# Reordering of the attention score matmuls with a per-bank release semaphore, and of the first-trip gate work on VectorE

A Trainium2 kernel in raw Bass, reviewed for correctness before it was run.

## The reference

~~~python
import jax, jax.numpy as jnp
from jax import lax
import numpy as np
D_MODEL = 1024
BATCH = 1
SEQ = 512
DEPTH = 1
DEC_BATCH = 8
DEC_SEQ = 1
PAST_LEN = 2048
PAGE_SIZE = 128
ATT_HEADS = 8
ATT_HEAD_DIM = 64
ATT_WIDTH = ATT_HEADS * ATT_HEAD_DIM
MOBA_BLOCK = 256
MOBA_TOPK = 3
ATT_QUERY_CHUNK = 64
M_HEADS = 4
M_WIDTH = D_MODEL
M_V_DIM = M_WIDTH // M_HEADS
M_QK_DIM = M_V_DIM // 2
M_QK_WIDTH = M_HEADS * M_QK_DIM
M_CONV = 4
M_CHUNK = 64
NORM_EPS = 1e-6
NEG_SCORE = -1e30
COLUMN_WIDTHS = (ATT_WIDTH, ATT_WIDTH, ATT_WIDTH, ATT_WIDTH, 2 * M_QK_WIDTH, M_WIDTH, M_WIDTH, M_WIDTH,
                 2 * M_HEADS, D_MODEL, D_MODEL)
kernel_name = "moba_mlstm_gated_parallel_decoder_step"
F32 = jnp.float32
def rms_norm(x, g):
    xf = x.astype(F32)
    y = xf * lax.rsqrt(jnp.mean(xf * xf, axis=-1, keepdims=True) + NORM_EPS)
    return (y * g.astype(F32)).astype(x.dtype)
def split_columns(z):
    parts, start = [], 0
    for w in COLUMN_WIDTHS:
        parts.append(z[..., start:start + w])
        start += w
    return parts
def moba_rows(q, k_means, t, ksel):
    j = t // MOBA_BLOCK
    nb = k_means.shape[2]
    s = jnp.einsum('bhqd,bhnd->bhqn', q.astype(F32), k_means)
    past = jnp.arange(nb, dtype=jnp.int32)[None, :] < j[:, None]
    s = jnp.where(past, s, NEG_SCORE)
    _, idx = lax.top_k(s, ksel)
    own = jnp.broadcast_to(j[:, None], idx.shape[:-1] + (1,)).astype(idx.dtype)
    blocks = jnp.concatenate([idx, own], axis=-1)
    block_ok = jnp.concatenate([idx < j[:, None], jnp.ones(own.shape, bool)], axis=-1)
    pos = blocks[..., None] * MOBA_BLOCK + jnp.arange(MOBA_BLOCK, dtype=jnp.int32)
    valid = block_ok[..., None] & (pos <= t[:, None, None])
    shp = pos.shape[:3] + (-1,)
    return pos.reshape(shp), valid.reshape(shp)
def block_attend(q, k_rows, v_rows, valid):
    s = jnp.einsum('bhqd,bhqrd->bhqr', q, k_rows).astype(F32) * (ATT_HEAD_DIM ** -0.5)
    p = jax.nn.softmax(jnp.where(valid, s, NEG_SCORE), axis=-1)
    return jnp.einsum('bhqr,bhqrd->bhqd', p.astype(v_rows.dtype), v_rows)
def moba_prompt(q, k, v):
    B, S = q.shape[:2]
    qh, kh, vh = (t.transpose(0, 2, 1, 3) for t in (q, k, v))
    nb = -(-S // MOBA_BLOCK)
    pad = nb * MOBA_BLOCK - S
    k_means = jnp.pad(kh.astype(F32), ((0, 0), (0, 0), (0, pad), (0, 0)))
    k_means = k_means.reshape(B, ATT_HEADS, nb, MOBA_BLOCK, ATT_HEAD_DIM).sum(3) / MOBA_BLOCK
    ksel = min(MOBA_TOPK, max(nb - 1, 1))
    qc = ATT_QUERY_CHUNK if S % ATT_QUERY_CHUNK == 0 else S
    nqc = S // qc
    q_chunks = jnp.moveaxis(qh.reshape(B, ATT_HEADS, nqc, qc, ATT_HEAD_DIM), 2, 0)
    t_chunks = jnp.arange(S, dtype=jnp.int32).reshape(nqc, qc)
    gather = jax.vmap(jax.vmap(lambda src, idx: src[idx]))
    def body(inp):
        q_blk, t = inp
        pos, valid = moba_rows(q_blk, k_means, t, ksel)
        pos = jnp.clip(pos, 0, S - 1)
        return block_attend(q_blk, gather(kh, pos), gather(vh, pos), valid)
    out = lax.map(body, (q_chunks, t_chunks))
    out = jnp.moveaxis(out, 0, 2).reshape(B, ATT_HEADS, S, ATT_HEAD_DIM)
    return out.transpose(0, 2, 1, 3).reshape(B, S, ATT_WIDTH)
def rows_from_cache(pool, layer, new, page_table, pos):
    DB, Qn, H = new.shape[:3]
    P = page_table.shape[1] * PAGE_SIZE
    b_idx = jnp.arange(DB, dtype=jnp.int32)[:, None, None, None]
    h_idx = jnp.arange(H, dtype=jnp.int32)[None, :, None, None]
    pp = jnp.clip(pos, 0, P - 1)
    page = page_table[b_idx, pp // PAGE_SIZE]
    past = pool[layer, page, pp % PAGE_SIZE, h_idx]
    fresh = new[b_idx, jnp.clip(pos - P, 0, Qn - 1), h_idx]
    return jnp.where((pos < P)[..., None], past, fresh.astype(past.dtype))
def moba_sample(q, k, v, cache_k, cache_v, page_table, layer):
    DB, Qn = q.shape[:2]
    n_pages = page_table.shape[1]
    P = n_pages * PAGE_SIZE
    nb = -(-(P + Qn) // MOBA_BLOCK)
    ksel = min(MOBA_TOPK, max(nb - 1, 1))
    page_sums = cache_k[layer, page_table].astype(F32).sum(2)
    page_block = jnp.arange(n_pages, dtype=jnp.int32) * PAGE_SIZE // MOBA_BLOCK
    t = P + jnp.arange(Qn, dtype=jnp.int32)
    sums = (jax.ops.segment_sum(jnp.moveaxis(page_sums, 1, 0), page_block, num_segments=nb)
            + jax.ops.segment_sum(jnp.moveaxis(k.astype(F32), 1, 0), t // MOBA_BLOCK, num_segments=nb))
    k_means = jnp.transpose(sums / MOBA_BLOCK, (1, 2, 0, 3))
    qh = q.transpose(0, 2, 1, 3)
    pos, valid = moba_rows(qh, k_means, t, ksel)
    k_rows = rows_from_cache(cache_k, layer, k, page_table, pos)
    v_rows = rows_from_cache(cache_v, layer, v, page_table, pos)
    out = block_attend(qh, k_rows.astype(qh.dtype), v_rows, valid)
    return out.transpose(0, 2, 1, 3).reshape(DB, Qn, ATT_WIDTH).astype(q.dtype)
def mlstm_cell(q, k, v, i_pre, f_pre, C0, n0, m0):
    B, H, L = q.shape[:3]
    lc = M_CHUNK if L % M_CHUNK == 0 else L
    nc = L // lc
    def chunks(a):
        return jnp.moveaxis(a.reshape((B, H, nc, lc) + a.shape[3:]), 2, 0)
    causal = jnp.tril(jnp.ones((lc, lc), bool))
    logf = jax.nn.log_sigmoid(f_pre)
    def step(carry, inp):
        C, n, m = carry
        qc, kc, vc, ic, lfc = inp
        b = jnp.cumsum(lfc, axis=-1)
        d = jnp.where(causal, b[..., :, None] - b[..., None, :] + ic[..., None, :], -jnp.inf)
        inter = b + m[..., None]
        m_t = jnp.maximum(inter, d.max(-1))
        w = jnp.exp(d - m_t[..., None])
        a = jnp.exp(inter - m_t)
        s = jnp.einsum('bhtd,bhsd->bhts', qc, kc) * w
        num = a[..., None] * jnp.einsum('bhvd,bhtd->bhtv', C, qc) + jnp.einsum('bhts,bhsv->bhtv', s, vc)
        den = a * jnp.einsum('bhd,bhtd->bht', n, qc) + s.sum(-1)
        h = num / jnp.maximum(jnp.abs(den), jnp.exp(-m_t))[..., None]
        g = b[..., -1:] - b + ic
        m_new = jnp.maximum(b[..., -1] + m, g.max(-1))
        ws = jnp.exp(g - m_new[..., None])
        a_end = jnp.exp(b[..., -1] + m - m_new)
        C_new = a_end[..., None, None] * C + jnp.einsum('bhs,bhsv,bhsd->bhvd', ws, vc, kc)
        n_new = a_end[..., None] * n + jnp.einsum('bhs,bhsd->bhd', ws, kc)
        return (C_new, n_new, m_new), h
    (C, n, m), h = lax.scan(step, (C0, n0, m0),
                            (chunks(q), chunks(k), chunks(v), chunks(i_pre), chunks(logf)))
    h = jnp.moveaxis(h, 0, 2).reshape(B, H, L, M_V_DIM)
    return h, C, n, m
def mlstm_branch(qk_pre, v, o_pre, if_pre, conv_buf, C0, n0, m0, w_conv, b_conv, m_norm_g):
    B, L, ch = qk_pre.shape
    xp = jnp.concatenate([conv_buf.astype(qk_pre.dtype), qk_pre], axis=1)
    qk = lax.conv_general_dilated(xp, w_conv.astype(xp.dtype)[:, None, :], (1,), 'VALID',
                                  dimension_numbers=('NWC', 'WIO', 'NWC'), feature_group_count=ch)
    qk = jax.nn.silu(qk + b_conv.astype(qk.dtype))
    q, k = jnp.split(qk, 2, axis=-1)
    def to_heads(a, d):
        return a.reshape(B, L, M_HEADS, d).transpose(0, 2, 1, 3).astype(F32)
    qh = to_heads(q, M_QK_DIM)
    kh = to_heads(k, M_QK_DIM) * (M_QK_DIM ** -0.5)
    vh = to_heads(v, M_V_DIM)
    gates = if_pre.transpose(0, 2, 1)
    h, C, n, m = mlstm_cell(qh, kh, vh, gates[:, :M_HEADS], gates[:, M_HEADS:],
                            C0.astype(F32), n0.astype(F32), m0.astype(F32))
    h = h.transpose(0, 2, 1, 3)
    h = h * lax.rsqrt(jnp.mean(h * h, axis=-1, keepdims=True) + NORM_EPS)
    h = h * m_norm_g.astype(F32).reshape(M_HEADS, M_V_DIM)
    h = h.reshape(B, L, M_WIDTH) * jax.nn.sigmoid(o_pre.astype(F32))
    return h.astype(v.dtype), xp[:, -(M_CONV - 1):], C, n, m
def layer(x, c, attend, conv_buf, C0, n0, m0, w_ada, b_ada, norm_g, w_in, b_if, w_conv, b_conv,
          m_norm_g, w_att, w_mlstm, w_out):
    B, L, _ = x.shape
    mod = jax.nn.silu(c) @ w_ada + b_ada
    shift, scale, gate = jnp.split(mod, 3, axis=-1)
    h = rms_norm(x, norm_g) * (1 + scale[:, None]) + shift[:, None]
    aq, ak, av, az, mqk, mv, mo, mz, mif, ga, gm = split_columns(h @ w_in)
    def att_heads(a):
        return a.reshape(B, L, ATT_HEADS, ATT_HEAD_DIM)
    k_rows, v_rows = att_heads(ak), att_heads(av)
    ya = attend(att_heads(aq), k_rows, v_rows)
    ym, conv_new, C, n, m = mlstm_branch(mqk, mv, mo, mif.astype(F32) + b_if.astype(F32), conv_buf,
                                         C0, n0, m0, w_conv, b_conv, m_norm_g)
    ya = (ya * jax.nn.silu(az)) @ w_att
    ym = (ym * jax.nn.silu(mz)) @ w_mlstm
    u = jax.nn.sigmoid(ga) * ya + jax.nn.sigmoid(gm) * ym
    y = x + gate[:, None] * (u @ w_out)
    return y, k_rows, v_rows, C, n, m, conv_new
def setup_inputs(seed: int = 0) -> dict:
    key = jax.random.key(seed)
    ks = jax.random.split(key, 24)
    n_pages = PAST_LEN // PAGE_SIZE
    n_phys = (DEC_BATCH * n_pages * 5) // 4
    d_in = sum(COLUMN_WIDTHS)
    def nrm(k, shape, s=1.0):
        return s * jax.random.normal(k, shape, F32)
    page_table = jax.random.permutation(ks[0], n_phys)[:DEC_BATCH * n_pages]
    page_table = page_table.reshape(DEC_BATCH, n_pages).astype(jnp.int32)
    b_if = jnp.concatenate([nrm(ks[1], (DEPTH, M_HEADS), 0.1),
                            jnp.linspace(3.0, 6.0, M_HEADS, dtype=F32)[None] + nrm(ks[2], (DEPTH, M_HEADS), 0.1)],
                           axis=-1)
    return {
        "x_prompt": nrm(ks[3], (BATCH, SEQ, D_MODEL)),
        "x_sample": nrm(ks[4], (DEC_BATCH, DEC_SEQ, D_MODEL)),
        "cache_k": nrm(ks[5], (DEPTH, n_phys, PAGE_SIZE, ATT_HEADS, ATT_HEAD_DIM)),
        "cache_v": nrm(ks[6], (DEPTH, n_phys, PAGE_SIZE, ATT_HEADS, ATT_HEAD_DIM)),
        "state_C": nrm(ks[7], (DEPTH, DEC_BATCH, M_HEADS, M_V_DIM, M_QK_DIM)),
        "state_n": nrm(ks[8], (DEPTH, DEC_BATCH, M_HEADS, M_QK_DIM)),
        "state_m": nrm(ks[9], (DEPTH, DEC_BATCH, M_HEADS), 0.5),
        "state_conv": nrm(ks[10], (DEPTH, DEC_BATCH, M_CONV - 1, 2 * M_QK_WIDTH)),
        "page_table": page_table,
        "c_prompt": nrm(ks[11], (BATCH, D_MODEL)),
        "c_sample": nrm(ks[12], (DEC_BATCH, D_MODEL)),
        "w_ada": nrm(ks[13], (DEPTH, D_MODEL, 3 * D_MODEL), 0.5 * D_MODEL ** -0.5),
        "b_ada": nrm(ks[14], (DEPTH, 3 * D_MODEL), 0.02),
        "norm_g": 1.0 + nrm(ks[15], (DEPTH, D_MODEL), 0.05),
        "w_in": nrm(ks[16], (DEPTH, D_MODEL, d_in), D_MODEL ** -0.5),
        "b_if": b_if,
        "w_conv": nrm(ks[17], (DEPTH, M_CONV, 2 * M_QK_WIDTH), M_CONV ** -0.5),
        "b_conv": nrm(ks[18], (DEPTH, 2 * M_QK_WIDTH), 0.02),
        "m_norm_g": 1.0 + nrm(ks[19], (DEPTH, M_WIDTH), 0.05),
        "w_att": nrm(ks[20], (DEPTH, ATT_WIDTH, D_MODEL), ATT_WIDTH ** -0.5),
        "w_mlstm": nrm(ks[21], (DEPTH, M_WIDTH, D_MODEL), M_WIDTH ** -0.5),
        "w_out": nrm(ks[22], (DEPTH, D_MODEL, D_MODEL), D_MODEL ** -0.5),
        "final_g": 1.0 + nrm(ks[23], (D_MODEL,), 0.05),
    }
def reference(x_prompt, x_sample, cache_k, cache_v, state_C, state_n, state_m, state_conv, page_table,
              c_prompt, c_sample, w_ada, b_ada, norm_g, w_in, b_if, w_conv, b_conv, m_norm_g,
              w_att, w_mlstm, w_out, final_g):
    B = x_prompt.shape[0]
    xp, xs = x_prompt, x_sample
    outs_p, outs_s = [], []
    for l in range(DEPTH):
        w = (w_ada[l], b_ada[l], norm_g[l], w_in[l], b_if[l], w_conv[l], b_conv[l], m_norm_g[l],
             w_att[l], w_mlstm[l], w_out[l])
        conv0 = jnp.zeros((B, M_CONV - 1, 2 * M_QK_WIDTH), xp.dtype)
        C0 = jnp.zeros((B, M_HEADS, M_V_DIM, M_QK_DIM), F32)
        n0 = jnp.zeros((B, M_HEADS, M_QK_DIM), F32)
        m0 = jnp.zeros((B, M_HEADS), F32)
        xp, *st_p = layer(xp, c_prompt, moba_prompt, conv0, C0, n0, m0, *w)
        attend_s = lambda q, k, v, l=l: moba_sample(q, k, v, cache_k, cache_v, page_table, l)
        xs, *st_s = layer(xs, c_sample, attend_s, state_conv[l], state_C[l], state_n[l], state_m[l], *w)
        outs_p.append(st_p)
        outs_s.append(st_s)
    k_p, v_p, C_p, n_p, m_p, conv_p = [jnp.stack([o[i] for o in outs_p]) for i in range(6)]
    k_s, v_s, C_s, n_s, m_s, conv_s = [jnp.stack([o[i] for o in outs_s]) for i in range(6)]
    y_prompt = rms_norm(xp, final_g)
    y_sample = rms_norm(xs, final_g)
    return (y_prompt, y_sample, k_p, v_p, C_p, n_p, m_p, conv_p, k_s, v_s, C_s, n_s, m_s, conv_s)
_drawn_inputs = setup_inputs
def setup_inputs(seed=0):
    import zlib
    import numpy as np
    out = dict(_drawn_inputs(seed))
    spreads = {}
    factors = {'cache_k': 8.0, 'cache_v': 8.0, 'm_norm_g': 8.0}
    for name, (base, spread) in spreads.items():
        noise = np.random.default_rng([zlib.crc32(name.encode()), seed]).standard_normal(out[name].shape)
        drawn = base * np.exp(spread * noise) if base else spread * noise
        out[name] = __import__('jax').numpy.asarray(drawn.astype(out[name].dtype))
    for name, factor in factors.items():
        out[name] = (out[name] * factor).astype(out[name].dtype)
    return out
~~~

## The kernel before

This version passed the check below.

Parts that the change does not touch are left out, as marked.

~~~python
from contextlib import ExitStack
import concourse.bass as bass
from concourse import mybir
ALU = mybir.AluOpType
ACT = mybir.ActivationFunctionType
F32 = mybir.dt.float32
F32R = mybir.dt.float32r
I32 = mybir.dt.int32
AX = mybir.AxisListType.X
P = 128
D = 1024
KT = D // P
T = 512
TT = T // P
B = 8
NT = T + B
HALF = NT // 2
AH, DH = 8, 64
AW = AH * DH
PAIRS = AW // P
MH, MQ, MV = 4, 128, 256
PAGE, PAGES = 128, 16
NBLK = 8
TOPK = 3
EPS = 1e-6
NEG = -1e30
SCALE = DH ** -0.5
KSCALE = MQ ** -0.5
CQ, CK, CV, CZ = 0, 512, 1024, 1536
CMQK, CMV, CMO, CMZ = 2048, 3072, 4096, 5120
CIF, CGA, CGM = 6144, 6152, 7176
T_ATT, T_ML = 0, 16
T_GATE = T_ML + 32
T_WA = T_GATE + 16
T_WM = T_WA + 8
T_OUT = T_WM + 8
T_ALL = T_OUT + 8
STEP_PAGES = 4
KV_SLOTS = 4
V_G, V_MG, V_BC, V_WC, V_BA = 0, 8, 16, 24, 56
V_ROWS = V_BA + 24
# ... lines 42 to 54 left out
def decoder_step(nc, I, O):
# ... lines 56 to 68 left out
    with ExitStack() as ctx:
        names = set()
        def sb(name, shape, dt=F32):
            return ctx.enter_context(nc.sbuf_tensor("sb_" + name, shape, dt))
        def sem(name):
            assert name not in names
            names.add(name)
            return ctx.enter_context(nc.semaphore(name))
        ps = ctx.enter_context(nc.psum_tensor("ps", [P, 8, 512], F32))
# ... lines 78 to 100 left out
        with nc.sbuf_tensor("sb_gated", [P, 6240], F32) as gated:
# ... lines 102 to 109 left out
        with nc.sbuf_tensor("sb_arenaA", [P, 10240], F32) as arenaA:
# ... lines 111 to 118 left out
        with nc.sbuf_tensor("sb_kqr", [B, 2304], F32R) as kqr:
# ... lines 120 to 123 left out
        with nc.sbuf_tensor("sb_arenaB", [P, 11900], F32) as arenaB:
# ... lines 125 to 185 left out
        G = sb("G", [P, 5, 2 * MH])
# ... lines 187 to 196 left out
        MR = sb("MR", [MH, T])
# ... lines 198 to 220 left out
        cvT = sb("cvT", [P, KT, B])
        vS = sb("vS", [P, KT, B])
        wsc = sb("wsc", [P, TT])
        dl = sb("dl", [P, 4, TT])
        ssm = sb("ssm", [P, TT])
        kqN = sb("kqN", [B, 2 * AW])
        ksN = kqN[:, :].rearrange("p (a n) -> p a n", a=2)
        nN = qsN[:, :].rearrange("p (h n) -> p h n", h=MH)
        nT = scr[0:B, 0:512].rearrange("p (h n) -> p h n", h=MH)
        dS = sb("dS", [B, 3, MH])
        abc = sb("abc", [P, B, 2 * MH])
        rbc = sb("rbc", [P, B, MH])
        dgS = sb("dgS", [B, B, 2 * MH])
        Cq = sb("Cq", [P, KT, B])
        sqS = sb("sqS", [P, KT, B])
        rmsS = sb("rmsS", [P, MH, B])
        ld_c, ld_vec, ld_small, ld_x, ld_xs = (sem(n) for n in ("ld_c", "ld_vec", "ld_small", "ld_x", "ld_xs"))
        ld_st, ld_n, ld_fin, ld_xo = (sem(n) for n in ("ld_st", "ld_n", "ld_fin", "ld_xo"))
        ld_ada = [sem(f"ld_ada{i}") for i in range(2)]
        ld_w = [sem(f"ld_w{i}") for i in range(4)]
        ld_page = [sem(f"ld_page{i}") for i in range(KV_SLOTS)]
        ld_C = [sem(f"ld_C{i}") for i in range(2)]
        hi_done = sem("hi_done")
        lo_done = sem("lo_done")
        z_done = sem("z_done")
        z_free = sem("z_free")
        page_free = [sem(f"page_free{i}") for i in range(KV_SLOTS)]
        pool_mult = sem("pool_mult")
        consts, id_rdy, ss_set, c_silu, t_c, c_T, t_vec, v_col = (
            sem(n) for n in ("consts", "id_rdy", "ss_set", "c_silu", "t_c", "c_T", "t_vec", "v_col"))
        ada_used, ada_ev, t_mod, mod_rdy, x_sq, x_var, x_std, x_nrm = (
            sem(n) for n in ("ada_used", "ada_ev", "t_mod", "mod_rdy", "x_sq", "x_var", "x_std", "x_nrm"))
        t_x, h_rdy, h_hi, h_lo, q_mm, q_ev, if_hi, if_lo = (
            sem(n) for n in ("t_x", "h_rdy", "h_hi", "h_lo", "q_mm", "q_ev", "if_hi", "if_lo"))
        gt_mm, gt_ev, g_mm, g_dve, g_act, g_pe, t_st, st_ev = (
            sem(n) for n in ("gt_mm", "gt_ev", "g_mm", "g_dve", "g_act", "g_pe", "t_st", "st_ev"))
        selc_rdy, qbc_mm, qbc_rdy, qk_done, smx, sexp, pnorm, pt_mm, pt_ev = (
            sem(n) for n in ("selc_rdy", "qbc_mm", "qbc_rdy", "qk_done", "smx", "sexp", "pnorm", "pt_mm", "pt_ev"))
        kn_mm, kn_ev, vn_mm, vn_ev, pv_done, ya_done = (
            sem(n) for n in ("kn_mm", "kn_ev", "vn_mm", "vn_ev", "pv_done", "ya_done"))
        sel_pe, sel_dve, sel_act, mx_read = sem("sel_pe"), sem("sel_dve"), sem("sel_act"), sem("mx_read")
        vsum_rdy, ys_mm, ys_ev, selm_rdy, mb_mm, w_exp, w_rdy, mlast_rdy, wsc_rdy = (
            sem(n) for n in ("vsum_rdy", "ys_mm", "ys_ev", "selm_rdy", "mb_mm", "w_exp", "w_rdy", "mlast_rdy", "wsc_rdy"))
        cv_rdy, sg_rdy, qk_rdy, st_mm, vt_mm, vt_ev, mpt_rdy, kt_mm, kw_rdy = (
            sem(n) for n in ("cv_rdy", "sg_rdy", "qk_rdy", "st_mm", "vt_mm", "vt_ev", "mpt_rdy", "kt_mm", "kw_rdy"))
        pv_mm, hn_ev, rs1_rdy, rs2_rdy, hn_rdy, cc_mm, c_ev, ht_mm, ym_done, v_one = (
            sem(n) for n in ("pv_mm", "hn_ev", "rs1_rdy", "rs2_rdy", "hn_rdy", "cc_mm", "c_ev", "ht_mm", "ym_done", "v_one"))
        sam_pe, sam_dve, sam_act, abc_rdy = sem("sam_pe"), sem("sam_dve"), sem("sam_act"), sem("abc_rdy")
        selg_rdy, kq_mm, cw_rdy, c_used, kq_used, cnew_rdy = (
            sem(n) for n in ("selg_rdy", "kq_mm", "cw_rdy", "c_used", "kq_used", "cnew_rdy"))
        fin_pe, fin_dve, fin_act, ya_rdy, ya_hi, ym_hi, ya_lo, ym_lo = (
            sem(n) for n in ("fin_pe", "fin_dve", "fin_act", "ya_rdy", "ya_hi", "ym_hi", "ya_lo", "ym_lo"))
        uu_rdy, u_hi, u_lo, ot_act, ot_rdy, ot_mm, y_acc, y_sq, y_var, y_std, y_rdy, y_gain, y_act, q_lo, kq_lo, st_y2 = (
            sem(n) for n in ("uu_rdy", "u_hi", "u_lo", "ot_act", "ot_rdy", "ot_mm", "y_acc", "y_sq", "y_var", "y_std", "y_rdy", "y_gain", "y_act",
                               "q_lo", "kq_lo", "st_y2"))
        st_k, st_v, st_misc, st_pre, st_c, st_y = (
            sem(n) for n in ("st_k", "st_v", "st_misc", "st_pre", "st_c", "st_y"))
        st_C = [sem(f"st_C{i}") for i in range(2)]
        dve_chain, act_chain, pool_chain = sem("dve_chain"), sem("act_chain"), sem("pool_chain")
        ADA_COLS = (1024, 1536, 0, 512, 2048, 2560)
        block = ctx.enter_context(nc.Block())
        @block.sync
        def _(sp):
            def tile(j, n, src):
                sp.wait_ge(lo_done, n + 1)
                sp.dma_start(wraw[:, j % 4, 0:src.shape[1], :], src).then_inc(ld_w[j % 4], 16)
            def step(pages, s, count, first):
                sp.wait_ge(page_free[s % 4], count)
                for i in range(STEP_PAGES):
                    number = sp.value_load(ptab[0:1, bass.ds(first + i, 1)], min_val=0, max_val=n_phys - 1)
                    sp.dma_start(page[:, s % 4, i * AW:(i + 1) * AW],
                                 pages[:, bass.ds(number, 1), :].rearrange("t o n -> t (o n)")
                                 ).then_inc(ld_page[s % 4], 16)
            sp.dma_start(cN[0:B, :], I["c_sample"]).then_inc(ld_c, 16)
# ... lines 295 to 334 left out
            attention(PAIRS - 1, ml_tile, 0)
            sp.wait_ge(qbc_mm, 2 * PAIRS)
            sp.dma_start(qsN[:, :], I["state_n"][0].rearrange("b h d -> b (h d)")).then_inc(ld_n, 16)
            def mlstm(h, following, hh):
# ... lines 339 to 389 left out
        def _(pe):
            mm = nc.tensor.matmul
            tr = nc.tensor.transpose
            def ztile(j, n, xH, xL, ks=KT, part_ready=None):
# ... lines 394 to 396 left out
                for k in range(ks):
                    if part_ready:
                        pe.wait_ge(part_ready, 2 + k + 1)
                    for w, xs_ in ((wH, (xH, xL)), (wL, (xH,))):
                        for x in xs_:
                            for a in range(2):
                                last = mm(ps[:, 2 * s + a, 0:HALF], w[:, s, k, :], x[:, k, a * HALF:(a + 1) * HALF],
                                          start=(k == 0 and w is wH and x is xH), stop=(k == ks - 1 and w is wL))
                last.then_inc(z_done, 1)
            pe.sem_inc(z_done, 2)
            pe.wait_ge(id_rdy, 1)
            pe.wait_ge(c_silu, 1)
# ... lines 409 to 439 left out
            modulation(3)
            pe.wait_ge(ada_ev, 4)
            pe.wait_ge(v_col, 1)
            mod_turn(0, 16)
            modulation(4)
            pe.wait_ge(h_rdy, 1)
            token_turn(2)
            pe.wait_ge(h_rdy, 2)
            token_turn(3)
            modulation(5)
            pe.wait_ge(ld_ada[0], 64)
            pe.wait_ge(h_rdy, 3)
            pe.wait_ge(consts, 1)
            pe.wait_ge(ada_ev, 5)
            for k in range(KT):
                last = mm(ps[0:B, 0, :], hS[:, k, :], ada[:, 0, k, :], start=(k == 0), stop=(k == KT - 1))
            last.then_inc(ada_used, 1)
            pe.wait_ge(ada_ev, 6)
            pe.wait_ge(mod_rdy, 1)
            mod_turn(16, 24)
            pe.wait_ge(ld_st, 16)
            pe.wait_ge(h_rdy, 4)
            for k in range(KT):
                last = tr(ps[:, 2, 24 * k:24 * k + 24], stC[:, k * P:(k + 1) * P], ident[0:24, 0:24])
            last.then_inc(t_st, 1)
            pe.wait_ge(h_lo, TT + 1)
            pe.wait_ge(if_lo, 1)
            pe.wait_ge(mod_rdy, 2)
            for k in range(KT):
                for x in (hH, hL):
                    for a in range(2):
                        last = mm(ps[0:4 * MH, 4 + a, 0:HALF], wif2[:, k, :], x[:, k, a * HALF:(a + 1) * HALF],
                                  start=(k == 0 and x is hH), stop=(k == KT - 1 and x is hL))
            last.then_inc(gt_mm, 1)
            pe.wait_ge(q_ev, 1)
            pe.wait_ge(st_ev, 1)
            def qk(e):
                r = slice(DH * e, DH * e + DH)
                for q, b, c in ((3, 4, 0), (2, 5, 0), (0, 5, 384), (1, 6, 0)):
                    last = mm(ps[:, b, c:c + (q + 1) * P], qT[r, q * P:(q + 1) * P], kT[r, 0:(q + 1) * P],
                              start=True, stop=True)
                last.then_inc(qk_done, 1)
            def ptrans(e):
                for k, b, c in ((0, 4, 0), (1, 5, 0), (3, 5, 384), (2, 6, 0)):
                    for q in range(k, TT):
                        last = tr(ps[:, b, c + (q - k) * P:c + (q - k + 1) * P], prA[:, e, q, k * P:(k + 1) * P],
                                  ident[:, :])
                last.then_inc(pt_mm, 1)
            def pv(e):
                for k in range(TT):
                    last = mm(ps[DH * e:DH * e + DH, 7, k * P:T], vN[:, k, DH * e:DH * e + DH], pT[:, k, k * P:T],
                              start=(k == 0), stop=(k == TT - 1))
                return last
            def query_copy(e, t, bank):
                pe.wait_ge(selc_rdy, 2 * t + e + 1)
                mm(ps[:, bank, :], selc[:, e, :], qsr[:, 0:AW], start=True, stop=False)
                mm(ps[:, bank, :], selc[:, e, :], qsr[:, AW:2 * AW], start=False, stop=True).then_inc(qbc_mm, 1)
            def attention(t, before):
                n = T_ATT + 4 * t
                ztile(0, n, hH, hL)
                if before:
                    pe.wait_ge(pnorm, 2 * t)
                    ptrans(1)
                else:
                    pe.wait_ge(gt_ev, 1)
                    pe.wait_ge(h_rdy, TT + 1)
                    for j in range(TT + 1):
                        tok = slice(j * P, min((j + 1) * P, NT))
                        last = mm(ps[0:tok.stop - tok.start, 6, 8 * j:8 * j + 8], gT[:, tok], pairsum[:, :],
                                  start=True, stop=True)
                    last.then_inc(g_mm, 1)
                ztile(1, n + 1, hH, hL)
                if not before:
                    pe.wait_ge(g_dve, 3)
                    for j in range(TT):
                        last = mm(ps[:, 7, MH * j:MH * j + MH], upper[:, :], lf[:, j, :], start=True, stop=(j == 0))
                        for i in range(j):
                            last = mm(ps[:, 7, MH * j:MH * j + MH], ones[:, :], lf[:, i, :], start=False,
                                      stop=(i == j - 1))
                    last.then_inc(g_pe, 1)
                pe.wait_ge(pt_ev, 2 * t + 1)
                query_copy(0, t, 4)
                if before:
                    pv(1).then_inc(pv_done, 1)
                pe.wait_ge(z_free, n + 4)
                pe.wait_ge(qbc_rdy, 2 * t + 1)
                qk(0)
                if not before:
                    pe.wait_ge(g_dve, 4)
                    for j in range(TT):
                        last = tr(ps[0:MH, 7, j * P:(j + 1) * P], ec[:, j, :], ident[:, :])
                    last.then_inc(g_pe, 1)
                ztile(2, n + 2, hH, hL)
                if not before:
                    pe.wait_ge(g_dve, 5)
                    for j in range(TT):
                        last = tr(ps[:, 7, MH * j:MH * j + MH], MR[:, j * P:(j + 1) * P], ident[0:MH, 0:MH])
                    last.then_inc(g_pe, 1)
                    pe.wait_ge(g_dve, 6)
                pe.wait_ge(ya_done, t + 1)
                for j in range(TT):
                    last = tr(ps[:, 7, j * P:(j + 1) * P], kT[:, j * P:(j + 1) * P], ident[:, :])
                last.then_inc(kn_mm, 1)
                ztile(3, n + 3, hH, hL)
                pe.wait_ge(kn_ev, t + 1)
                pe.wait_ge(z_free, n + 5)
                for j in range(TT):
                    last = tr(ps[:, 7, j * P:(j + 1) * P], vT[:, j * P:(j + 1) * P], ident[:, :])
                last.then_inc(vn_mm, 1)
                pe.wait_ge(pnorm, 2 * t + 1)
                ptrans(0)
                pe.wait_ge(vn_ev, t + 1)
                query_copy(1, t, 7)
                pe.wait_ge(pt_ev, 2 * t + 2)
                qk(1)
                pe.wait_ge(qbc_rdy, 2 * t + 2)
                pv(0)
            pe.wait_ge(q_lo, 1)
            attention(0, False)
            with pe.Fori(0, PAIRS - 1) as t:
                attention(t + 1, True)
            def page_sums(h, bank):
                pe.wait_ge(vsum_rdy, h)
                for e in range(2):
                    for c in range(PAIRS):
                        last = mm(ps[:, bank, PAIRS * e + c:PAIRS * e + c + 1], vacc[:, e, c * P:(c + 1) * P], ones[:, 0:1],
                                  start=True, stop=True)
                last.then_inc(ys_mm, 1)
            def spread_max(h):
                pe.wait_ge(selm_rdy, h + 1)
                pe.wait_ge(c_ev, h + 1)
                mm(ps[:, 7, :], selm, MR[:, :], start=True, stop=True).then_inc(mb_mm, 1)
            def mlstm(h, first):
                n = T_ML + 8 * h
                if not first:
                    ztile(0, n, hH, hL)
                    ztile(1, n + 1, hH, hL)
                    spread_max(h)
                    ztile(2, n + 2, hH, hL)
                    ztile(3, n + 3, hH, hL)
                    pe.wait_ge(hn_ev, 4 * h + 1)
                pe.wait_ge(sg_rdy, 2 * h + 2)
                pe.wait_ge(qk_rdy, h + 1)
                pe.wait_ge(ym_done, h + 1)
                for k, b, c in ((0, 4, 0), (1, 5, 0), (3, 5, 384), (2, 6, 0)):
                    last = mm(ps[:, b, c:c + T - k * P], qkc[:, 1, k * P:(k + 1) * P], qkc[:, 0, k * P:T],
                              start=True, stop=True)
                last.then_inc(st_mm, 1)
                if first:
                    pe.wait_ge(sel_dve, 4)
                    tr(ps[0:B * AH, 7, 0:P], mxA[:, :], ident[:, :]).then_inc(sel_pe, 1)
# ... lines 591 to 648 left out
            ztile(0, T_ML, hH, hL)
            pe.wait_ge(pnorm, 2 * PAIRS)
            ptrans(1)
            ztile(1, T_ML + 1, hH, hL)
            pe.wait_ge(pt_ev, 2 * PAIRS + 1)
            pv(1).then_inc(pv_done, 1)
            ztile(2, T_ML + 2, hH, hL)
# ... lines 656 to 726 left out
                    pe.wait_ge(fin_dve, 1)
                    mm(ps[:, 4, 0:64], ones[:, :], sqS[:, :, :].rearrange("p k b -> p (k b)"), start=True, stop=True)\
                        .then_inc(fin_pe, 1)
            pe.wait_ge(ym_lo, 3)
            with pe.Fori(0, 2) as t:
                for j in range(4):
                    ztile(j, T_WM + 4 * t + j, hH, hL)
            def out_turn(s, j):
                pe.wait_ge(ot_rdy, j + 1)
                pe.wait_ge(y_acc, j + 1)
                for i in range(TT):
                    tr(ps[:, 4 + 2 * s, i * P:(i + 1) * P], oT[:, s, i * P:(i + 1) * P], ident[:, :])
                tr(ps[0:B, 5 + 2 * s, 0:P], oT[:, s, T:NT], ident[:, :]).then_inc(ot_mm, 1)
            ztile(0, T_OUT, uH, uL, part_ready=u_lo)
            ztile(1, T_OUT + 1, uH, uL)
            with pe.Fori(0, 3) as t:
                for s in range(2):
                    out_turn(s, 2 * t + s)
                    ztile(s, T_OUT + 2 * t + 2 + s, uH, uL)
            out_turn(0, 6)
            out_turn(1, 7)
        @block.scalar
        def _(act):
            chain = Chain(act, act_chain)
            f = nc.scalar.activation
            def high(j, n, quad, ks=KT):
                act.wait_ge(ld_w[j % 4], 16 * (quad + 1))
                act.wait_ge(z_done, n + 1)
                f(wH[:, j % 2, 0:ks], wraw[:, j % 4, 0:ks], ACT.Copy).then_inc(hi_done, 1)
            def leave(j, n, *dests):
                act.wait_ge(z_done, n + 3)
                for dst, func in dests:
                    ins = f(halves(dst), zps(j % 2), func)
                ins.then_inc(z_free, 1)
            act.sem_inc(z_free, 2)
            act.sem_inc(pt_ev, 1)
            act.sem_inc(hn_ev, 1)
            act.sem_inc(c_ev, 1)
            act.sem_inc(st_k, 16)
            act.sem_inc(st_v, 16)
            for e in range(2):
                act.sem_inc(st_C[e], 16)
            act.sem_inc(st_c, 32)
            for row, name in ((V_G, "norm_g"), (V_MG, "m_norm_g"), (V_BC, "b_conv"), (V_WC, "w_conv"),
                              (V_BA, "b_ada")):
                src = I[name][0:1] if name != "w_conv" else I[name][0]
                n = (src.shape[0] * src.shape[1]) // P
                act.dma_start(vrow[row:row + n, :], src.rearrange("a (r n) -> (a r) n", n=P)).then_inc(ld_vec, 16)
            act.wait_ge(ld_c, 32)
            f(cN, cN, ACT.Silu).then_inc(c_silu, 1)
            def ada_leave(i):
                act.wait_ge(ada_used, i + 1)
                f(mod[:, ADA_COLS[i]:ADA_COLS[i] + 512], ps[0:9, i % 2, :], ACT.Copy).then_inc(ada_ev, 1)
            ada_leave(0)
            act.wait_ge(ld_x, 16)
            act.wait_ge(ld_xs, 16)
            act.wait_ge(ss_set, 1)
            for j in range(TT):
                chain(f(sqj, xt[:, j, :], ACT.Square, accum_out=ss[:, j:j + 1]))
            f(sqj[0:B, :], xsN, ACT.Square, accum_out=ss[0:B, 4:5]).then_inc(x_sq, 1)
            act.wait_ge(x_var, 1)
            f(ss[:, :], rstd[:, :], ACT.Sqrt).then_inc(x_std, 1)
            for i in range(1, 4):
                ada_leave(i)
            act.wait_ge(ld_small, 64)
            f(wif2[:, :, 0:2 * MH], wif[:, :, :], ACT.Copy).then_inc(if_hi, 1)
            def h_high(i, j):
                act.wait_ge(h_rdy, i)
                f(hH[:, :, j * P:(j + 1) * P], htmp[:, j % 2], ACT.Copy).then_inc(h_hi, 1)
            h_high(1, 0)
            h_high(2, 1)
            act.wait_ge(h_rdy, 3)
            f(hH[:, :, T:NT], hS[:, :, :], ACT.Copy).then_inc(h_hi, 1)
            ada_leave(4)
            h_high(4, 2)
            h_high(5, 3)
            high(0, 0, 0)
            ada_leave(5)
            high(1, 1, 0)
            act.wait_ge(ada_used, 7)
            f(qsr[:, 0:AW], ps[0:B, 0, :], ACT.Copy)
            f(qsN[:, :], ps[0:B, 0, :], ACT.Copy).then_inc(q_ev, 1)
            act.wait_ge(t_st, 1)
            f(stT[:, :, :].rearrange("p k n -> p (k n)"), ps[:, 2, 0:192], ACT.Copy).then_inc(st_ev, 1)
            act.wait_ge(gt_mm, 1)
            f(halves(gT), ps[0:4 * MH, 4:6, 0:HALF], ACT.Copy).then_inc(gt_ev, 1)
            def gate_logs():
                act.wait_ge(g_dve, 2)
                chain(f(gf[:, :, :], gf[:, :, :], ACT.Exp))
                f(gf[:, :, :], gf[:, :, :], ACT.Ln, bias=1.0).then_inc(g_act, 1)
            def gate_exps():
                act.wait_ge(g_dve, 6)
                f(em[:, :, :], mt[:, :, :], ACT.Exp, scale=-1.0).then_inc(g_act, 1)
                act.wait_ge(g_dve, 7)
                f(aw[:, :, :], aw[:, :, :], ACT.Exp)
                f(gs[:, 2, :], gs[:, 1, :], ACT.Exp, scale=-1.0).then_inc(g_act, 1)
                act.dma_start(O["m_s"][0], gs[:, 1, :]).then_inc(st_misc, 16)
                act.dma_start(O["m_p"][0], mt[P - 1:P, TT - 1, :]).then_inc(st_misc, 16)
            def rows_out(dst, t):
                return dst.rearrange("o b (j p) h d -> p (o b j) (h d)", p=P)[:, :, bass.ds(t * P, P)]
            def weights(e, t):
                act.wait_ge(smx, 2 * t + e + 1)
                for q, b, c in ((3, 4, 0), (2, 5, 0), (0, 5, 384), (1, 6, 0)):
                    last = f(prA[:, e, q, 0:(q + 1) * P], ps[:, b, c:c + (q + 1) * P], ACT.Exp,
                             bias=nmx[:, e, q:q + 1], scale=SCALE, accum_out=rsum[:, e, q:q + 1])
                last.then_inc(sexp, 1)
            def turned(e, t):
                act.wait_ge(pt_mm, 2 * t + e + 1)
                for k, b, c in ((0, 4, 0), (1, 5, 0), (3, 5, 384), (2, 6, 0)):
                    last = f(pT[:, k, k * P:T], ps[:, b, c:c + T - k * P], ACT.Copy)
                last.then_inc(pt_ev, 1)
            def copy_out(e, t, before):
                if before:
                    for slot in range(KV_SLOTS):
                        act.wait_ge(page_free[slot], 2 * t + e)
                act.wait_ge(qbc_mm, 2 * t + e + 1)
                f(qbc[:, e, :], ps[:, 4 + 3 * e, :], ACT.Copy).then_inc(qbc_rdy, 1)
            def attention(t, before):
                n, quad = T_ATT + 4 * t, t
                high(2, n + 2, quad)
                leave(0, n, (qT, ACT.Copy))
                if before:
                    turned(1, t - 1)
                else:
                    gate_logs()
                leave(1, n + 1, (kT, ACT.Copy))
                copy_out(0, t, before)
                high(3, n + 3, quad)
                weights(0, t)
                leave(0, n + 2, (vT, ACT.Copy))
                act.wait_ge(kn_mm, t + 1)
                act.wait_ge(st_k, 16 * t + 16)
                f(kN, ps[:, 7, :].rearrange("p (j n) -> p j n", j=TT), ACT.Copy).then_inc(kn_ev, 1)
                act.wait_ge(kn_ev, t + 1)
                act.dma_start(rows_out(O["k_p"], t), kN).then_inc(st_k, 16)
                high(0, n + 4, quad + 1)
                if not before:
                    gate_exps()
                act.wait_ge(vn_mm, t + 1)
                act.wait_ge(st_v, 16 * t + 16)
                f(vN, ps[:, 7, :].rearrange("p (j n) -> p j n", j=TT), ACT.Copy).then_inc(vn_ev, 1)
                act.wait_ge(vn_ev, t + 1)
                act.dma_start(rows_out(O["v_p"], t), vN).then_inc(st_v, 16)
                turned(0, t)
                copy_out(1, t, before)
                leave(1, n + 3, (yaT[:, bass.ds(t, 1), :].rearrange("p o n -> p (o n)"), ACT.Silu))
                high(1, n + 5, quad + 1)
# ... lines 874 to 1036 left out
            def squares(j):
# ... lines 1038 to 1041 left out
                chain(f(osq[0:B, 0:P], xs2[:, col], ACT.Square, accum_out=ssq[0:B, j, 4:5]))
                act.sem_inc(y_sq, 1)
            for j in range(8):
                n = T_OUT + j
# ... lines 1046 to 1054 left out
                act.wait_ge(ot_act, j + 1)
                act.sem_inc(z_free, 1)
                if j >= 1:
                    squares(j - 1)
# ... lines 1059 to 1072 left out
        def _(pool):
# ... lines 1074 to 1079 left out
            def low(j, n, ks=KT):
                pool.wait_ge(hi_done, n + 1)
                tt(wL[:, j % 2, 0:ks], wraw[:, j % 4, 0:ks], wH[:, j % 2, 0:ks].bitcast(F32), ALU.subtract)\
                    .then_inc(lo_done, 1)
            pool.sem_inc(lo_done, 4)
            for slot in range(KV_SLOTS):
                pool.sem_inc(page_free[slot], 1)
            pool.sem_inc(u_lo, 2)
            fill(ident[:, :], 0.0, [[-1, P]], 1, ALU.not_equal, 1.0).then_inc(id_rdy, 1)
            nc.gpsimd.memset(ones[:, :], 1.0)
# ... lines 1090 to 1113 left out
            tt(qsr[:, AW:2 * AW], qsN[:, :], qsr[:, 0:AW].bitcast(F32), ALU.subtract).then_inc(q_lo, 1)
            def key_step(s, t):
                pool.wait_ge(ld_page[s % 4], 64 * (2 * t + s // 4 + 1))
                pool.wait_ge(qbc_rdy, 2 * t + s // 4 + 1)
                four = page[:, s % 4, :].rearrange("p (g n) -> p g n", g=STEP_PAGES)
                tt(four, four, qbc[:, s // 4:s // 4 + 1, :].broadcast_to([P, STEP_PAGES, AW]), ALU.mult)\
                    .then_inc(pool_mult, 1)
            def attention(t, before):
                n = T_ATT + 4 * t
                if before:
                    key_step(3, t - 1)
                low(2, n + 2)
                if before:
                    key_step(5, t - 1)
                low(3, n + 3)
                if before:
                    key_step(7, t - 1)
                low(0, n + 4)
                low(1, n + 5)
# ... lines 1133 to 1139 left out
            def value_step(s, h):
                pool.wait_ge(ld_page[s % 4], 64 * (8 + 2 * h + s // 4 + 1))
                heads = page[:, s % 4, :].rearrange("p (g n) -> p g n", n=DH)
                tt(heads, heads, score[:, bass.ds((8 * h + s) * 32, 32)].unsqueeze(2).broadcast_to([P, 32, DH]),
                   ALU.mult).then_inc(pool_mult, 1)
            key_step(3, PAIRS - 1)
            low(2, T_ML + 2)
            key_step(5, PAIRS - 1)
            low(3, T_ML + 3)
            key_step(7, PAIRS - 1)
            pool.wait_ge(ya_done, 1 + PAIRS)
            nc.gpsimd.memset(v1[:, :, MV:MV + 1], 1.0).then_inc(v_one, 1)
# ... lines 1152 to 1232 left out
        def _(dve):
# ... lines 1234 to 1236 left out
            def over(ap, n):
                return ap.unsqueeze(len(ap.shape)).broadcast_to(list(ap.shape) + [n])
            dve.sem_inc(ya_done, 1)
            dve.sem_inc(ym_done, 1)
            dve.sem_inc(c_used, 2)
            dve.sem_inc(kq_used, 2)
            dve.sem_inc(y_acc, 2)
            v.memset(ss[:, :], 1.0).then_inc(ss_set, 1)
            dve.wait_ge(t_c, 1)
# ... lines 1246 to 1308 left out
            def causal_max(e, t):
                dve.wait_ge(qk_done, 2 * t + e + 1)
                for q, b, c in ((3, 4, 0), (2, 5, 0), (0, 5, 384), (1, 6, 0)):
                    own = ps[:, b, c + q * P:c + (q + 1) * P]
# ... lines 1313 to 1316 left out
                chain(last)
                v.tensor_scalar(nmx[:, e, :], mx[:, e, :], -SCALE, None, ALU.mult).then_inc(smx, 1)
            def normalise(e, t):
                dve.wait_ge(sexp, 2 * t + e + 1)
                chain(v.reciprocal(rinv[:, e, :], rsum[:, e, :]))
                for q in range(TT):
                    last = v.tensor_scalar(prA[:, e, q, 0:(q + 1) * P], prA[:, e, q, 0:(q + 1) * P],
                                           rinv[:, e, q:q + 1], None, ALU.mult)
                last.then_inc(pnorm, 1)
            def key_step(s, t):
                if s in (3, 5, 7):
                    dve.wait_ge(pool_mult, 3 * t + (s - 3) // 2 + 1)
                else:
                    dve.wait_ge(ld_page[s % 4], 64 * (2 * t + s // 4 + 1))
                    dve.wait_ge(qbc_rdy, 2 * t + s // 4 + 1)
                    four = page[:, s % 4, :].rearrange("p (g n) -> p g n", g=STEP_PAGES)
                    chain(tt(four, four, qbc[:, s // 4:s // 4 + 1, :].broadcast_to([P, STEP_PAGES, AW]), ALU.mult))
                v.tensor_reduce(score[:, bass.ds((8 * t + s) * 32, 32)],
                                page[:, s % 4, :].rearrange("p (g n) -> p g n", n=DH), AX, ALU.add)\
                    .then_inc(page_free[s % 4], 1)
            def next_selector(e, t):
                dve.wait_ge(qbc_mm, 2 * t + e + 1)
                v.tensor_copy(selc[:, e, :], rowsel[:, bass.ds(2 * t + e + 2, 1), :].rearrange("p o n -> p (o n)"))\
                    .then_inc(selc_rdy, 1)
            def finish(t):
                normalise(1, t)
                for s in (2, 3, 4):
                    key_step(s, t)
                dve.wait_ge(z_free, T_ATT + 4 * t + 6)
                dve.wait_ge(pv_done, t + 1)
                ya = yaT[:, bass.ds(t, 1), 0:T].rearrange("p o n -> p (o n)")
                tt(ya, ya, ps[:, 7, :], ALU.mult).then_inc(ya_done, 1)
            def attention(t, before):
                n = T_ATT + 4 * t
                if before:
                    finish(t - 1)
                else:
                    gates_in()
                    gate_sums()
                next_selector(0, t)
                causal_max(0, t)
                if not before:
                    gate_max()
                if before:
                    key_step(6, t - 1)
                normalise(0, t)
                if before:
                    key_step(5, t - 1)
                    key_step(7, t - 1)
                key_step(0, t)
                if not before:
                    gate_stabilisers()
                for i, src, at in ((0, qT, 3), (1, kT, 4), (2, vT, 5)):
                    dve.wait_ge(z_free, n + at)
                    v.tensor_copy(qkvS[:, i, bass.ds(t, 1), :].rearrange("p o n -> p (o n)"), src[:, T:NT])
                causal_max(1, t)
                next_selector(1, t)
                key_step(1, t)
            for e in range(2):
                v.tensor_copy(selc[:, e, :], rowsel[:, e, :]).then_inc(selc_rdy, 1)
            attention(0, False)
            with dve.Fori(0, PAIRS - 1) as t:
                chain.loop(t, 2 * 1 + 2 * 2 + 5 * 1)
                attention(t + 1, True)
            chain.end(PAIRS - 1)
            finish(PAIRS - 1)
            def convolve(e, h):
                dve.wait_ge(z_free, T_ML + 8 * h + 3 + e)
                acc = cacc[:, e, :]
                def tap(j):
                    return vcol[:, bass.ds(h + (V_WC + KT * j + MH * e), 1)]
                chain(v.tensor_scalar(acc, pre[:, e, 0:T], tap(0), vcol[:, bass.ds(h + (V_BC + MH * e), 1)],
                                      ALU.mult, ALU.add))
                for j in range(1, 4):
                    last = v.scalar_tensor_tensor(acc, pre[:, e, j:j + T], tap(j), acc, ALU.mult, ALU.add)
                    if j < 3:
                        chain(last)
                last.then_inc(cv_rdy, 1)
                v.tensor_copy(preS[:, bass.ds(h + MH * e, 1), :].rearrange("p o n -> p (o n)"), pre[:, e, T:T + 11])
            dve.wait_ge(ya_done, 1 + PAIRS)
            v.tensor_copy(selm, rowsel[0:MH, 0, :]).then_inc(selm_rdy, 1)
            tt(tS[:, :, :], qkvS[:, 0], qkvS[:, 1], ALU.mult).then_inc(sel_dve, 1)
            for s in (5, 6, 7):
                key_step(s, PAIRS - 1)
            for slot in range(KV_SLOTS):
                dve.wait_ge(page_free[slot], 1 + 2 * PAIRS)
            dve.wait_ge(sel_dve, 1)
            dve.sem_inc(sel_dve, 1)
            dve.wait_ge(st_k, 16 * (1 + PAIRS))
            dve.wait_ge(st_v, 16 * (1 + PAIRS))
# ... lines 1407 to 1440 left out
            chain(tt(mx3, ps[:, 7, 128:192].rearrange("p (b h) -> p b h", b=B), selfp[:, :, :], ALU.max))
            dve.sem_inc(mx_read, 1)
            tt(by_bh, by_bh, over(mx3, PAGES), ALU.subtract)
            tt(selfp[:, :, :], selfp[:, :, :], mx3, ALU.subtract).then_inc(sel_dve, 1)
# ... lines 1445 to 1447 left out
            def choice_normalise():
                dve.wait_ge(sel_pe, 7)
                chain(tt(mx3, ps[:, 7, 256:320].rearrange("p (b h) -> p b h", b=B), selfp[:, :, :], ALU.add))
                dve.sem_inc(mx_read, 1)
                chain(v.reciprocal(mx3, mx3))
                tt(by_bh, by_bh, over(mx3, PAGES), ALU.mult)
                tt(selfp[:, :, :], selfp[:, :, :], mx3, ALU.mult).then_inc(sel_dve, 1)
                dve.wait_ge(sel_dve, 8)
            def value_step(s, h, first):
# ... lines 1457 to 1473 left out
                if s == 7:
                    dve.wait_ge(page_free[3], 8 + 2 * h + 3)
                    dve.sem_inc(vsum_rdy, 1)
            def mlstm(h, first):
                n = T_ML + 8 * h
# ... lines 1479 to 1588 left out
            chain(tt(yaT[:, :, T:NT], yaT[:, :, T:NT], tS[:, :, :], ALU.mult))
            dve.sem_inc(ya_rdy, 1)
            def new_state(e, t, leaving=None):
                dve.wait_ge(kq_mm, 2 * t + e + 1)
# ... lines 1593 to 1675 left out
_INS = ["x_prompt", "x_sample", "cache_k", "cache_v", "state_C", "state_n", "state_m", "state_conv",
        "page_table", "c_prompt", "c_sample", "w_ada", "b_ada", "norm_g", "w_in", "b_if", "w_conv",
        "b_conv", "m_norm_g", "w_att", "w_mlstm", "w_out", "final_g"]
_OUTS = [("y_p", (1, T, D)), ("y_s", (B, 1, D)),
# ... lines 1680 to 1685 left out
def kernel(**inputs):
# ... lines 1687 to 1691 left out
    for name in _INS:
        a = np.ascontiguousarray(inputs[name])
        arrays["in_" + name] = a
        ins[name] = nc.dram_tensor("in_" + name, a.shape, mybir.dt.from_np(a.dtype), kind="ExternalInput").ap()
    for name, shape in _OUTS:
        outs[name] = nc.dram_tensor("out_" + name, shape, F32, kind="ExternalOutput").ap()
# ... lines 1698 to 1701 left out
~~~

## The change

The change shortens waits on TensorE in the attention trips. The first head's score matmuls start on PSUM banks 5 and 6 while ScalarE is still copying the broadcast query out of bank 4. The second head's first score matmul starts once bank 4 of the turned probabilities has been copied, announced by a new semaphore `pt4_ev`. On VectorE the first trip finishes the gate stabilisers before it takes up the first page step, so TensorE gets its bank 7 release sooner.

~~~diff
--- before.py
+++ after.py
@@ -253,10 +253,11 @@
         t_x, h_rdy, h_hi, h_lo, q_mm, q_ev, if_hi, if_lo = (
             sem(n) for n in ("t_x", "h_rdy", "h_hi", "h_lo", "q_mm", "q_ev", "if_hi", "if_lo"))
         gt_mm, gt_ev, g_mm, g_dve, g_act, g_pe, t_st, st_ev = (
             sem(n) for n in ("gt_mm", "gt_ev", "g_mm", "g_dve", "g_act", "g_pe", "t_st", "st_ev"))
-        selc_rdy, qbc_mm, qbc_rdy, qk_done, smx, sexp, pnorm, pt_mm, pt_ev = (
-            sem(n) for n in ("selc_rdy", "qbc_mm", "qbc_rdy", "qk_done", "smx", "sexp", "pnorm", "pt_mm", "pt_ev"))
+        selc_rdy, qbc_mm, qbc_rdy, qk_done, smx, sexp, pnorm, pt_mm, pt_ev, pt4_ev = (
+            sem(n) for n in ("selc_rdy", "qbc_mm", "qbc_rdy", "qk_done", "smx", "sexp", "pnorm", "pt_mm", "pt_ev",
+                           "pt4_ev"))
         kn_mm, kn_ev, vn_mm, vn_ev, pv_done, ya_done = (
             sem(n) for n in ("kn_mm", "kn_ev", "vn_mm", "vn_ev", "pv_done", "ya_done"))
         sel_pe, sel_dve, sel_act, mx_read = sem("sel_pe"), sem("sel_dve"), sem("sel_act"), sem("mx_read")
         vsum_rdy, ys_mm, ys_ev, selm_rdy, mb_mm, w_exp, w_rdy, mlast_rdy, wsc_rdy = (
@@ -472,11 +473,18 @@
                                   start=(k == 0 and x is hH), stop=(k == KT - 1 and x is hL))
             last.then_inc(gt_mm, 1)
             pe.wait_ge(q_ev, 1)
             pe.wait_ge(st_ev, 1)
-            def qk(e):
+            def qk(e, t):
                 r = slice(DH * e, DH * e + DH)
-                for q, b, c in ((3, 4, 0), (2, 5, 0), (0, 5, 384), (1, 6, 0)):
+                if e == 1:
+                    pe.wait_ge(pt4_ev, 2 * t + 2)
+                for q, b, c in (((2, 5, 0), (0, 5, 384), (1, 6, 0), (3, 4, 0)),
+                                ((3, 4, 0), (2, 5, 0), (0, 5, 384), (1, 6, 0)))[e]:
+                    if e == 0 and b == 4:
+                        pe.wait_ge(qbc_rdy, 2 * t + 1)
+                    if e == 1 and q == 2:
+                        pe.wait_ge(pt_ev, 2 * t + 2)
                     last = mm(ps[:, b, c:c + (q + 1) * P], qT[r, q * P:(q + 1) * P], kT[r, 0:(q + 1) * P],
                               start=True, stop=True)
                 last.then_inc(qk_done, 1)
             def ptrans(e):
@@ -521,10 +529,9 @@
                 query_copy(0, t, 4)
                 if before:
                     pv(1).then_inc(pv_done, 1)
                 pe.wait_ge(z_free, n + 4)
-                pe.wait_ge(qbc_rdy, 2 * t + 1)
-                qk(0)
+                qk(0, t)
                 if not before:
                     pe.wait_ge(g_dve, 4)
                     for j in range(TT):
                         last = tr(ps[0:MH, 7, j * P:(j + 1) * P], ec[:, j, :], ident[:, :])
@@ -549,10 +556,9 @@
                 pe.wait_ge(pnorm, 2 * t + 1)
                 ptrans(0)
                 pe.wait_ge(vn_ev, t + 1)
                 query_copy(1, t, 7)
-                pe.wait_ge(pt_ev, 2 * t + 2)
-                qk(1)
+                qk(1, t)
                 pe.wait_ge(qbc_rdy, 2 * t + 2)
                 pv(0)
             pe.wait_ge(q_lo, 1)
             attention(0, False)
@@ -759,8 +765,9 @@
                     ins = f(halves(dst), zps(j % 2), func)
                 ins.then_inc(z_free, 1)
             act.sem_inc(z_free, 2)
             act.sem_inc(pt_ev, 1)
+            act.sem_inc(pt4_ev, 1)
             act.sem_inc(hn_ev, 1)
             act.sem_inc(c_ev, 1)
             act.sem_inc(st_k, 16)
             act.sem_inc(st_v, 16)
@@ -833,8 +840,10 @@
             def turned(e, t):
                 act.wait_ge(pt_mm, 2 * t + e + 1)
                 for k, b, c in ((0, 4, 0), (1, 5, 0), (3, 5, 384), (2, 6, 0)):
                     last = f(pT[:, k, k * P:T], ps[:, b, c:c + T - k * P], ACT.Copy)
+                    if b == 4:
+                        last.then_inc(pt4_ev, 1)
                 last.then_inc(pt_ev, 1)
             def copy_out(e, t, before):
                 if before:
                     for slot in range(KV_SLOTS):
@@ -1362,11 +1371,11 @@
                 normalise(0, t)
                 if before:
                     key_step(5, t - 1)
                     key_step(7, t - 1)
-                key_step(0, t)
                 if not before:
                     gate_stabilisers()
+                key_step(0, t)
                 for i, src, at in ((0, qT, 3), (1, kT, 4), (2, vT, 5)):
                     dve.wait_ge(z_free, n + at)
                     v.tensor_copy(qkvS[:, i, bass.ds(t, 1), :].rearrange("p o n -> p (o n)"), src[:, T:NT])
                 causal_max(1, t)
~~~

## The check

The check is the build for the chip, then a run in the instruction-level simulator with its race detector on. The run must end, and the outputs must be finite and agree with the reference within bounds. The ways it can end:

A. it passes
B. a data race: two accesses to the same memory (SBUF, PSUM or DRAM) that nothing orders, a PSUM bank conflict among them
C. a semaphore race: a wait that different increments can meet, or an increment or clear that is not ordered with a wait and can change what the wait sees
D. deadlock or hang: instructions wait on each other for ever, whether the build finds the cycle, the simulator stops, or the run times out
E. NaN or inf turns up in an output or on the way
F. wrong values: finite, but they differ from the reference by more than the check allows
G. a read of memory that was never written or still holds another tile's data, or an access out of bounds
H. the build refuses the kernel: no space, an operand or instruction that the hardware rules do not allow, or a check of the builder such as low-precision accumulation
I. the chip stops the program with an error

## The review, before the run

**Bank 4, first head.** `query_copy(0, t, 4)` writes bank 4, and ScalarE's `copy_out` reads it and increments `qbc_rdy`. `qk(0, t)` now puts (3, 4, 0) last, behind `if e == 0 and b == 4: pe.wait_ge(qbc_rdy, 2 * t + 1)`. The overwrite is ordered as before.

**Banks 5 and 6, first head.** These are now written without the `qbc_rdy` wait, so another wait must free them.
- For t ≥ 1 the last reader is `turned(1, t-1)`. `pt_ev` starts at 1 and stands at 2t+e+2 after `turned(e, t)`, so `turned(1, t-1)` brings it to 2t+1. PE still waits `pt_ev, 2 * t + 1` before `query_copy(0, t, 4)`.
- For t = 0, banks 4 and 5 held the gate product, released by `gt_ev`. Bank 6 held the turned gates, and PE has passed `g_dve, 3` before `qk(0, 0)`.
- The ScalarE work behind the first `qbc_rdy` includes only `g_dve, 2`, so dropping the wait loses no VectorE ordering there.

**Operands.** `z_free, n + 4` stays ahead of `qk(0, t)`. With the initial 2, that value means `leave(0, n)` and `leave(1, n+1)` have written qT and kT.

**Bank 4, second head.** `turned` copies (0, 4, 0) first and attaches `pt4_ev` to that activation. `pt4_ev` starts at 1, so after the bank 4 copy of `turned(0, t)` it is 2t+2, the value waited for: 2, 4, 6, 8 over the four trips. `turned(1, t-1)` leaves only 2t+1, so the wait cannot pass one copy early. While PE writes bank 4, the copies left in `turned(0, t)` on ScalarE read only banks 5 and 6, so the two do not conflict.

**Banks 5 and 6, second head.** `if e == 1 and q == 2` puts `pt_ev, 2 * t + 2` before the first bank 5 write, and bank 6 follows it. `pv(0)` comes later still, so every slice of pT is complete when it is read.

**Completion.** `qk_done` sits on the last matmul of either order, still one increment per call. TensorE matmuls complete in program order, as the Trainium skill's TensorE page states, so the reordered list is covered for `causal_max`. Every score matmul is `start=True, stop=True`, and the two outputs in bank 5 keep their relative order. Nothing accumulates across them.

**Semaphore ownership.** All `pt4_ev` increments come from ScalarE in queue order, and only PE waits on it, as with `pt_ev`. The last `turned(1, PAIRS-1)` leaves an unused 9, which is harmless. The visible list grows from 154 to 155 semaphores, below the 256 on the core, of which some are reserved.

**VectorE reorder.** This is the place that deserves the least trust, because the body of `gate_stabilisers` is not shown. Only t = 0 changes.
- The danger is a cycle: `key_step(0, 0)` releases `page_free[0]`, which the loader may need before it fetches tile 4, and ScalarE's `high(0, n + 4, quad + 1)` waits for that tile before `gate_exps`.
- A cycle would need the stabilisers to wait for `gate_exps` or for other work that needs that release. The visible handshake runs the other way: `gate_exps` waits for `g_dve` 6 and 7.
- The PE result the stabilisers need is the third `g_pe`. It follows `ztile(2, 2)`, which uses tile 2.
- `normalise(0, 0)` already preceded `key_step(0, 0)`. It needs `weights(0, 0)`, which follows `high(3, 3)` on ScalarE, so tiles 0 to 3 were already reachable without that release.

**Data under the reorder.** `key_step` touches page, qbc and score, while the visible stabiliser outputs are mt, aw and gs. The `chain` in `normalise` and the `g_pe` wait separate the stabilisers from earlier gate writes, so they did not depend on the chain wait in `key_step`. The chain count is the same in total, and the per-trip figure `2 * 1 + 2 * 2 + 5 * 1` is untouched. `copy_out(0, 1)` still waits for every `page_free` to reach 2, so qbc is not overwritten early.

**Safe by inspection.** Both visible `qk` calls pass `t`. The arithmetic and operands are unchanged, so numerics do not move. The `e`, `b` and `q` tests are Python integers resolved at build time.

Chances: A 0.91, B 0.03, C 0.01, D 0.03, E 0.002, F 0.005, G 0.003, H 0.01, I 0.00.

Forecast: A

## The result

The version passed the check.

## Why

**Bank 4 under the first head's scores.** `query_copy(0, t, 4)` writes the broadcast query into bank 4, and `copy_out(0, ...)` reads it on ScalarE. The score matmul that overwrites bank 4 is now last in its list, behind `if e == 0 and b == 4:` and `pe.wait_ge(qbc_rdy, 2 * t + 1)`. Without that inner wait, TensorE could overwrite bank 4 during the ScalarE read, which is a PSUM race and can corrupt `qbc` (not run).

**Banks 5 and 6 under the first head's scores.** These no longer wait for `qbc_rdy`, and the two earlier waits below cover them for t ≥ 1. In the first trip PE has also passed `gt_ev, 1` and `g_dve, 3`; the VectorE code that would read the gates in bank 6 is left out.
- `pe.wait_ge(pt_ev, 2 * t + 1)` stands before `query_copy(0, t, 4)`. The count starts at 1, so for t ≥ 1 it reaches 2t+1 only when `turned(1, t-1)` has copied all its banks.
- `pe.wait_ge(z_free, n + 4)` stands before `qk(0, t)`. With the initial 2, it covers ScalarE up to `leave(1, n + 1, ...)`.

In ScalarE's order only `copy_out(0, ...)` lies between that leave and the `qbc_rdy` increment. That call touches bank 4 and `qbc`, never bank 5 or 6. Its `page_free` waits keep `qbc` from being overwritten early.

**The new count.** `pt4_ev` starts at 1 through `act.sem_inc(pt4_ev, 1)`. Each `turned` adds one, on its bank 4 copy.
- `turned(0, t)` brings it to 2t+2, so the four trips wait for 2, 4, 6 and 8.
- `turned(1, t-1)` leaves 2t+1, one short of the value waited for.
- Waiting for 2t+1 would therefore pass early, and PE could overwrite probabilities not yet copied (not run).
- Without the initial increment, `turned(0, 0)` would leave 1. In PE order `qk(1, 0)` comes before the next trip's `ptrans(1)`. The next increment, in `turned(1, 0)`, waits for that `ptrans(1)`, so PE would wait for ever (not run).

**Banks 5 and 6 under the second head's scores.** The list for e = 1 is 3, 2, 0, 1, so q == 2 is the first write to bank 5. `pe.wait_ge(pt_ev, 2 * t + 2)` stands there, and q = 0 and q = 1 follow it. Testing `q == 0` instead would have left the first bank 5 write unguarded (not run).

**Completion.** `qk_done` sits on the last matmul of either list. The Trainium skill's TensorE page says that matmuls complete in program order, so `causal_max` may read all three banks after it.

**VectorE order.** `gate_stabilisers` runs only in the first trip, so the VectorE code of the three loop trips is unchanged, and so is `2 * 1 + 2 * 2 + 5 * 1` in `chain.loop`. In the first trip `normalise(0, t)` already stood before `key_step(0, t)`. The release of `page_free[0]` was therefore never needed to reach the first scores. In the new order the run ended and the race detector found nothing.

**Not settled.** The bodies of `gate_stabilisers`, `Chain` and the sync engine's `attention` are left out. That the swap is free of a cycle or a lost order thus rests on the passing run more than on lines that can be read. Nothing shown gives a time, so any gain is unmeasured.

## On a chip

The skill's PSUM page says that the chip does not arbitrate two engines in one bank and quadrant but raises an error, while accesses to different banks ran clean on trn2. The new overlap of ScalarE reading one bank while TensorE writes another therefore rests on the waits in the code. No chip run is shown, neither for that overlap under real timing nor for a gain in speed.

## The review in hindsight

The forecast was right. The deciding step was the count of `pt4_ev`: 2t+2 after the bank 4 copy of `turned(0, t)` and only 2t+1 after `turned(1, t-1)`. That shows that the wait cannot pass one copy early and is met once `turned(0, t)` has made that copy. The other half was asking what still frees banks 5 and 6 once `qbc_rdy` no longer stands before them, and answering it with `pt_ev, 2 * t + 1`.

One statement is firmer than its support: "so they did not depend on the chain wait in `key_step`". It speaks of a body that is not printed and names a `g_pe` wait inside it that can only be inferred. The review did mark this place as deserving the least trust, and the run closed it.

The review could also have used `z_free, n + 4` for the banks. That wait covers all ScalarE work up to the leave just before `copy_out`, so the dropped wait gave up the order after `copy_out` itself and, in the later trips, after the VectorE key steps whose `page_free` counts `copy_out` waits for.

## What to carry to other kernels

When one wait in front of several PSUM writes is split per bank, list for each bank its last reader and find the wait that still covers it. Put each wait at the first write to its bank in the new order, and check that the completion increment still sits on the last matmul. For a new counting semaphore that one engine raises by 1 in its queue order, work out its value after the increment just before the wanted one: the lowest wait that covers the wanted one is exactly one higher, with any initial increment included. The PSUM page states that the chip does not arbitrate a collision, so the order has to come from waits in the code.
